# A change to a kernel

A Trainium2 kernel in Tile. Each change is traced through the code before it is run; then its result is given, and at the end why.

## The inputs

From the reference program:

~~~python
D_MODEL = 1024
BATCH = 1
SEQ = 1024
DEPTH = 1
D_MIX = D_MODEL
D_RWKV = D_MIX // 2
D_CONV = D_MIX - D_RWKV
HEAD_DIM = 64
N_RWKV_HEADS = D_RWKV // HEAD_DIM
N_CONV_GROUPS = D_CONV // HEAD_DIM
W_LORA = 32
A_LORA = 32
V_LORA = 32
G_LORA = 96
CONV_WIDTH = 31
FFN_CONV_WIDTH = 3
D_FF = 2816
GLU_COLS = 2 * D_CONV
RWKV_COLS = 3 * D_RWKV + W_LORA + A_LORA + G_LORA
COLS_FIRST = GLU_COLS + RWKV_COLS
COLS_REST = COLS_FIRST + V_LORA
RMS_EPS = 1e-6
LN_EPS = 1e-5
GN_EPS = 64e-5
kernel_name = "rwkv7_conformer_hymba_convffn_trunk"
_drawn_inputs = setup_inputs
def setup_inputs(seed: int = 0) -> dict:
    key = jax.random.key(seed)
    ks = iter(jax.random.split(key, 40))
    f32 = jnp.float32
    def nrm(shape, scale):
        return jax.random.normal(next(ks), shape, f32) * scale
    def unif(shape, lo, hi):
        return jax.random.uniform(next(ks), shape, f32, lo, hi)
    L, Lr = DEPTH, DEPTH - 1
    return {
        "x": nrm((BATCH, SEQ, D_MODEL), 1.0),
        "w_in_first": nrm((D_MODEL, COLS_FIRST), D_MODEL ** -0.5),
        "mu_first": unif((RWKV_COLS,), 0.0, 1.0),
        "w_in_rest": nrm((Lr, D_MODEL, COLS_REST), D_MODEL ** -0.5),
        "mu_rest": unif((Lr, RWKV_COLS + V_LORA), 0.0, 1.0),
        "vres_v0": nrm((Lr, D_RWKV), 0.5),
        "vres_up": nrm((Lr, V_LORA, D_RWKV), 0.1),
        "decay_w0": unif((L, D_RWKV), -6.0, 1.0),
        "decay_up": nrm((L, W_LORA, D_RWKV), 0.1),
        "iclr_a0": nrm((L, D_RWKV), 0.5),
        "iclr_up": nrm((L, A_LORA, D_RWKV), 0.1),
        "gate_up": nrm((L, G_LORA, D_RWKV), G_LORA ** -0.5),
        "k_k": 0.85 + nrm((L, D_RWKV), 0.05),
        "k_a": 1.0 + nrm((L, D_RWKV), 0.05),
        "r_k": nrm((L, N_RWKV_HEADS, HEAD_DIM), 0.1),
        "lnx_g": 1.0 + nrm((L, D_RWKV), 0.05),
        "lnx_b": nrm((L, D_RWKV), 0.01),
        "cconv_w": nrm((L, CONV_WIDTH, D_CONV), CONV_WIDTH ** -0.5),
        "cconv_b": nrm((L, D_CONV), 0.01),
        "cln_g": 1.0 + nrm((L, D_CONV), 0.05),
        "cln_b": nrm((L, D_CONV), 0.01),
        "w_out": nrm((L, D_MIX, D_MODEL), D_MIX ** -0.5),
        "norm_pre_mix": 1.0 + nrm((L, D_MODEL), 0.05),
        "norm_post_mix": 1.0 + nrm((L, D_MODEL), 0.05),
        "norm_pre_ffn": 1.0 + nrm((L, D_MODEL), 0.05),
        "norm_post_ffn": 1.0 + nrm((L, D_MODEL), 0.05),
        "ffn_up": nrm((L, D_MODEL, 2 * D_FF), D_MODEL ** -0.5),
        "ffn_conv_w": nrm((L, FFN_CONV_WIDTH, 2 * D_FF), FFN_CONV_WIDTH ** -0.5),
        "ffn_conv_b": nrm((L, 2 * D_FF), 0.01),
        "ffn_down": nrm((L, D_FF, D_MODEL), D_FF ** -0.5),
    }
def setup_inputs(seed=0):
    import zlib
    import numpy as np
    out = dict(_drawn_inputs(seed))
    spreads = {}
    factors = {'decay_up': 3.732, 'lnx_b': 8.0, 'cconv_b': 4.803, 'cln_b': 8.0, 'ffn_conv_b': 7.022}
    for name, (base, spread) in spreads.items():
        noise = np.random.default_rng([zlib.crc32(name.encode()), seed]).standard_normal(out[name].shape)
        drawn = base * np.exp(spread * noise) if base else spread * noise
        out[name] = __import__('jax').numpy.asarray(drawn.astype(out[name].dtype))
    for name, factor in factors.items():
        out[name] = (out[name] * factor).astype(out[name].dtype)
    return out
~~~

## The kernel

This version passes the check below.

~~~python
import math
from contextlib import ExitStack, contextmanager
from types import SimpleNamespace
import numpy as np
import concourse.bacc as bacc
import concourse.bass as bass
import concourse.mybir as mybir
import concourse.tile as tile
from concourse.bass_utils import run_bass_kernel_spmd
F32 = mybir.dt.float32
F32R = mybir.dt.float32r
BF16 = mybir.dt.bfloat16
AF = mybir.ActivationFunctionType
ALU = mybir.AluOpType
AX = mybir.AxisListType
PSUM = bass.MemoryType.PSUM
DRAM = bass.MemoryType.DRAM
P = 128
SEQ = 1024
D = 1024
KT = D // P
HALF = 512
QUARTER = 256
CH = 64
NCH = QUARTER // CH
NH = 8
D_RWKV = 512
D_CONV = 512
W_LORA = 32
A_LORA = 32
G_LORA = 96
CONV_W = 31
D_FF = 2816
FT = D_FF // P
GLU = 2 * D_CONV
RMS_EPS = 1e-6
LN_EPS = 1e-5
GN_EPS = 64e-5
DECAY = math.exp(-0.5)
POOL_LO = 0
WB = (2, 2, 2)
BUFS = {"rk": 4, "v": 2, "wa": 1, "gd": 1, "pt": 6, "l8": 5, "d": 1, "cb": 5, "r": 3,
        "bvg": 2, "y": 1, "mixr": 1, "co": 6, "c": 4, "cacc": 1, "t2": 2}
PRIO = {"rwkv": 1000, "norm": 200000, "conv": 300000, "proj": 400000}
PARAMS = [
    ("mu_r", 4), ("mu_k", 4), ("mu_v", 4), ("mu_wa", 1), ("mu_g", 1),
    ("k_k", 4), ("k_a", 4), ("r_k", 4), ("lnx_g", 4), ("lnx_b", 4),
    ("w0", 4), ("a0", 4), ("cb", 4), ("cln_g", 4), ("cln_b", 4),
    ("pre_mix", 8), ("pre_ffn", 8), ("cw", 4 * CONV_W),
    ("fw", 3 * 2 * FT), ("fb", 2 * FT),
]
POFF = {}
_o = 0
for _n, _c in PARAMS:
    POFF[_n] = _o
    _o += _c
NPAR = _o
CONSTS = [("ident", 128), ("blk", 128), ("mask", 65), ("scan", 256)]
COFF = {}
_o = 0
for _n, _c in CONSTS:
    COFF[_n] = (_o, _o + _c)
    _o += _c
NCONST = _o
def constants():
    c = np.zeros((P, NCONST), np.float32)
    def put(name, v):
        c[:, COFF[name][0]:COFF[name][1]] = v
    i = np.arange(P)
    put("ident", np.eye(P))
    put("blk", (i[:, None] // 64) == (i[None, :] // 64))
    put("mask", (i[:, None] % CH) <= np.arange(-1, CH)[None, :])
    put("scan", (np.arange(QUARTER) % CH != 0)[None, :])
    return c
class Trunk:
    def __init__(self, ctx, tc, a):
        self.ctx, self.tc, self.nc, self.a = ctx, tc, tc.nc, a
        self.at = dict(PRIO)
        self.n = self.nw = 0
        self.pool_lo = 0
    def nm(self, s):
        self.n += 1
        return f"{s}_{self.n}"
    @contextmanager
    def stream(self, name):
        old, self.tc.cur_priority = self.tc.cur_priority, self.at[name]
        yield
        self.at[name], self.tc.cur_priority = self.tc.cur_priority, old
    def bank(self, tag="pb"):
        return self.psum.tile([P, 512], F32, tag=tag, bufs=self.banks[tag], name=self.nm(tag))
    def tl(self, tag, shape, dt=F32):
        return self.mix.tile(shape, dt, tag=tag, bufs=BUFS[tag], name=self.nm(tag))
    def par(self, name, j, n=P):
        c = POFF[name] + j
        return self.params[:n, c:c + 1]
    def con(self, name):
        return self.const[:, COFF[name][0]:COFF[name][1]]
    def mm(self, out, lhsT, rhs, start=True, stop=True, skip=False):
        return self.nc.tensor.matmul(out, lhsT, rhs, start=start, stop=stop, skip_group_check=skip)
    def after(self, i, first):
        self.tc.add_manual_dep(
            i.ins, first.ins.name,
            mybir.DependencyInfo(mybir.DependencyClass.NoSync, mybir.DependencyReason.DATA),
            reason="the bank's first matmul clears it")
    def transpose(self, out, in_, n=P):
        self.nc.tensor.transpose(out, in_, self.con("ident")[:n, :n])
    def rstd(self, out, ssum, scale, eps, tag="var"):
        n = out.shape[1]
        v = self.small.tile([P, 8], F32, tag=tag, name=self.nm("var"))
        self.nc.vector.tensor_scalar(v[:, :n], ssum, scale, eps, ALU.mult, ALU.add)
        self.nc.gpsimd.tensor_tensor(out, v[:, :n], self.mhalf[:, :n], ALU.pow)
    def split(self, hi, lo, src, pool=False):
        self.nc.scalar.copy(hi, src)
        eng = self.nc.gpsimd if pool else self.nc.vector
        eng.tensor_tensor(lo, src, hi.bitcast(F32), ALU.subtract)
    def weight(self, src, shape):
        with self.tc.high_priority():
            raw = self.wp.tile(shape, F32, tag="wr", bufs=WB[0], name=self.nm("wr"))
            self.nc.sync.dma_start(raw, src)
            hi = self.wp.tile(shape, F32R, tag="wh", bufs=WB[1], name=self.nm("wh"))
            lo = self.wp.tile(shape, F32R, tag="wl", bufs=WB[2], name=self.nm("wl"))
            self.nw += 1
            self.split(hi, lo, raw, self.nw % 4 < self.pool_lo)
        return hi, lo
    def setup(self):
        nc, tc, ctx, a = self.nc, self.tc, self.ctx, self.a
        pool = lambda name, **kw: ctx.enter_context(tc.tile_pool(name=name, bufs=1, **kw))
        self.cp = pool("const")
        self.small = ctx.enter_context(tc.tile_pool(name="small", bufs=6))
        self.wp = ctx.enter_context(tc.tile_pool(name="wp", bufs=1))
        self.hp = ctx.enter_context(tc.tile_pool(name="hp", bufs=2 * KT))
        self.dp = pool("dram", space=DRAM)
        cp = self.cp
        self.params = cp.tile([P, NPAR], F32, name="params")
        nc.sync.dma_start(self.params, a["params"])
        self.const = cp.tile([P, NCONST], F32, name="const")
        nc.sync.dma_start(self.const, a["consts"])
        self.mhalf = cp.tile([P, 8], F32, name="mhalf")
        nc.gpsimd.memset(self.mhalf, -0.5)
        self.mixd = self.dp.tile([SEQ, D], F32, name="mixd")
        self.x1d = self.dp.tile([SEQ, D], F32, name="x1d")
        self.ssq = cp.tile([P, 8, 4], F32, name="ssq")
    def setup_mixer(self, ctx):
        nc, tc, a = self.nc, self.tc, self.a
        pool = lambda name, bufs=1: ctx.enter_context(tc.tile_pool(name=name, bufs=bufs))
        cp = pool("mconst")
        self.mix = pool("mix")
        self.psum = ctx.enter_context(tc.tile_pool(name="psum", bufs=1, space=PSUM))
        self.banks = {"pb": 2, "pn": 1, "pe": 2}
        self.xs = [self.psum.tile([P, 512], F32, name=f"xs{g}") for g in range(2)]
        self.Y = self.psum.tile([P, 512], F32, name="Y")
        self.lora = cp.tile([P, 2, D_RWKV], F32, name="lora")
        nc.sync.dma_start(self.lora, a["lora"])
        n = POFF["k_k"]
        self.omu = cp.tile([P, n], F32, name="omu")
        nc.vector.tensor_scalar(self.omu, self.params[:, :n], -1.0, 1.0, ALU.mult, ALU.add)
        ka = POFF["k_a"]
        self.hw0 = cp.tile([P, 8], F32, name="hw0")
        nc.vector.tensor_scalar(self.hw0, self.params[:, POFF["w0"]:POFF["w0"] + 8], 0.5, None, ALU.mult)
        self.ka = cp.tile([P, 8], F32, name="ka")
        ka = self.params[:, POFF["k_a"]:POFF["k_a"] + 4]
        nc.vector.tensor_scalar(self.ka[:, 0:4], ka, 0.5, None, ALU.mult)
        nc.vector.tensor_scalar(self.ka[:, 4:8], ka, -0.5, 1.0, ALU.mult, ALU.add)
        self.hcw = cp.tile([P, 4 * CONV_W], F32, name="hcw")
        nc.vector.tensor_scalar(self.hcw, self.params[:, POFF["cw"]:POFF["cw"] + 4 * CONV_W], 0.5, None, ALU.mult)
        self.carry = cp.tile([P, n], F32, name="carry")
        self.ccarry = cp.tile([P, 4, CONV_W - 1], F32, name="ccarry")
    def channels(self, rows, gname, hs, toks):
        nc = self.nc
        n = len(rows) * P
        per = 512 // n
        for k0 in range(0, KT, per):
            ps = self.bank("pn")
            for i in range(per):
                k = k0 + i
                for t, row in enumerate(rows):
                    o = (k % 4) * P
                    self.transpose(ps[:, i * n + t * P:i * n + (t + 1) * P], row[k // 4][:, o:o + P])
            for i in range(per):
                g = self.par(gname, k0 + i)
                hi, lo = hs[k0 + i]
                pv = ps[:, i * n:(i + 1) * n]
                nc.scalar.activation(hi[:, toks], pv, AF.Copy, scale=g)
                nc.vector.scalar_tensor_tensor(lo[:, toks], pv, g, hi[:, toks].bitcast(F32), ALU.mult, ALU.subtract)
    def pairs(self, what):
        return [tuple(self.hp.tile([P, HALF], F32R, tag="h", name=self.nm(what)) for _ in range(2))
                for _ in range(KT)]
    def norm_rows(self, h, rows):
        nc = self.nc
        for t, row in enumerate(rows):
            rs = slice(h * HALF + t * P, h * HALF + (t + 1) * P)
            ss = self.small.tile([P, 4], F32, tag="ss", name=self.nm("ss"))
            for j in range(2):
                nc.sync.dma_start(row[j], self.a["x"][rs, j * 512:(j + 1) * 512])
                junk = self.tl("pt", [P, 512])
                nc.scalar.activation(junk, row[j], AF.Square, accum_out=ss[:, j:j + 1])
            nc.vector.tensor_tensor(ss[:, 2:3], ss[:, 0:1], ss[:, 1:2], ALU.add)
            self.rstd(ss[:, 3:4], ss[:, 2:3], 1.0 / D, RMS_EPS)
            for j in range(2):
                nc.scalar.activation(row[j], row[j], AF.Copy, scale=ss[:, 3:4])
    def project(self, src, m, hs):
        ps = self.bank()
        for j in range(2):
            wh, wl = self.weight(src[j], [P, 4, m])
            for kk in range(4):
                hi, lo = hs[4 * j + kk]
                first, last = j == 0 and kk == 0, j == 1 and kk == 3
                self.mm(ps[:m], wh[:, kk], hi, start=first, stop=False)
                self.mm(ps[:m], wh[:, kk], lo, start=False, stop=False)
                self.mm(ps[:m], wl[:, kk], hi, start=False, stop=last)
        return ps
    def shift(self, ps, out, mu, h, n=P):
        nc = self.nc
        m = self.params[:n, mu:mu + 1]
        with self.tc.high_priority():
            nc.scalar.activation(out, ps[:n], AF.Copy, scale=self.omu[:n, mu:mu + 1])
            if h == 1:
                nc.vector.scalar_tensor_tensor(
                    out[:, 0:1], self.carry[:n, mu:mu + 1], m, out[:, 0:1], ALU.mult, ALU.add)
            else:
                nc.vector.tensor_copy(self.carry[:n, mu:mu + 1], ps[:n, HALF - 1:HALF])
            nc.vector.scalar_tensor_tensor(
                out[:, 1:], ps[:n, :HALF - 1], m, out[:, 1:], ALU.mult, ALU.add)
    def wa_in(self, h, hs, st):
        nc = self.nc
        ps = self.project(self.a["w_wa"], 64, hs)
        wa = self.tl("wa", [64, HALF])
        self.shift(ps, wa, POFF["mu_wa"], h, 64)
        nc.scalar.activation(wa[:W_LORA], wa[:W_LORA], AF.Tanh)
        st["wa"] = wa
    def gate_in(self, h, hs, st):
        nc = self.nc
        ps = self.project(self.a["w_g"], G_LORA, hs)
        g = self.tl("gd", [G_LORA, HALF])
        self.shift(ps, g, POFF["mu_g"], h, G_LORA)
        nc.scalar.activation(g, g, AF.Tanh, scale=0.5)
        nc.vector.tensor_scalar(g, g, 0.5, 0.5, ALU.mult, ALU.add)
        st["g"] = g
    def rkv_in(self, h, hs, st, name):
        name, pp = name
        j = "rkv".index(name)
        t = self.tl("v" if name == "v" else "rk", [P, 2, HALF])
        for l in range(2):
            i = 4 * j + 2 * pp + l
            self.shift(self.project(self.a["w_in"][i], P, hs), t[:, l], POFF["mu_r"] + i, h)
        st[name, pp] = t
    def glu_in(self, h, hs, st, i):
        nc, a = self.nc, self.a
        ps2 = self.project(a["w_in"][16 + i], P, hs)
        c = self.tl("c", [P, CONV_W - 1 + HALF])
        with self.tc.high_priority():
            nc.scalar.activation(c[:, CONV_W - 1:], ps2, AF.Tanh, scale=0.5)
        ps1 = self.project(a["w_in"][12 + i], P, hs)
        if h == 0:
            nc.gpsimd.memset(c[:, :CONV_W - 1], 0.0)
        else:
            nc.gpsimd.tensor_copy(c[:, :CONV_W - 1], self.ccarry[:, i])
        with self.tc.high_priority():
            nc.vector.scalar_tensor_tensor(c[:, CONV_W - 1:], c[:, CONV_W - 1:], 1.0, ps1, ALU.add, ALU.mult)
        if h == 0:
            nc.gpsimd.tensor_copy(self.ccarry[:, i], c[:, HALF:])
        st["c", i] = c
    def conv(self, st, i):
        nc = self.nc
        c, co = st["c", i], self.tl("co", [P, HALF])
        st["co", i] = co
        w = lambda j: self.hcw[:, i * CONV_W + j:i * CONV_W + j + 1]
        nc.scalar.activation(co, c[:, :HALF], AF.Identity, scale=w(0), bias=self.par("cb", i))
        for j in range(1, CONV_W):
            nc.vector.scalar_tensor_tensor(co, c[:, j:j + HALF], w(j), co, ALU.mult, ALU.add)
    def conv_norm(self, st):
        nc = self.nc
        co = [st["co", i] for i in range(4)]
        for t in range(4):
            sl = slice(t * P, (t + 1) * P)
            ps = self.bank("pn")
            for i in range(4):
                self.transpose(ps[:, i * P:(i + 1) * P], co[i][:, sl])
            bs = self.small.tile([P, 6], F32, tag="cs", name=self.nm("bs"))
            nc.vector.bn_stats(bs, ps)
            mv = self.small.tile([P, 4], F32, tag="cs", name=self.nm("mv"))
            nc.vector.bn_aggr(mv[:, 0:2], bs)
            self.rstd(mv[:, 2:3], mv[:, 1:2], 1.0, LN_EPS, "cv")
            xn = self.tl("t2", [P, D_CONV])
            nc.vector.tensor_scalar(xn, ps, mv[:, 0:1], mv[:, 2:3], ALU.subtract, ALU.mult)
            ps = self.bank("pn")
            for i in range(4):
                self.transpose(ps[:, i * P:(i + 1) * P], xn[:, i * P:(i + 1) * P])
            for i in range(4):
                nc.scalar.activation(co[i][:, sl], ps[:, i * P:(i + 1) * P], AF.Silu,
                                     bias=self.par("cln_b", i), scale=self.par("cln_g", i))
    def elementwise(self, q, st):
        nc = self.nc
        off = (q % 2) * QUARTER
        tok = slice(off, off + QUARTER)
        w3 = lambda t: t.rearrange("p l (c t) -> p l c t", c=NCH)
        flat = lambda t: t.rearrange("p l t -> p (l t)")
        temp = lambda: self.tl("pt", [P, 2, QUARTER])
        halves = [slice(l * QUARTER, (l + 1) * QUARTER) for l in range(2)]
        w = SimpleNamespace(off=off, st=st, GD=[], bon=[], R=[], CB=[], bv=[])
        w.GE = self.small.tile([P, NCH, NH], F32, tag="GE", bufs=2, name=self.nm("GE"))
        w.AR, w.BK = (self.tl("l8", [P, 4, NCH, 2, CH]) for _ in range(2))
        kks = []
        for pp in range(2):
            k, kk = st["k", pp][:, :, tok], temp()
            ss = self.bank("pe")
            for l in range(2):
                nc.scalar.activation(kk[:, l], k[:, l], AF.Square, scale=self.par("k_k", 2 * pp + l))
            self.mm(ss, self.con("blk"), flat(kk))
            nc.vector.tensor_scalar(flat(kk), ss, 1e-24, None, ALU.max)
            kks.append(kk)
        for kk in kks:
            nc.scalar.activation(kk, kk, AF.Ln)
        for kk in kks:
            nc.scalar.activation(kk, kk, AF.Exp, scale=-0.5)
        for pp in range(2):
            r, k = (st[n, pp][:, :, tok] for n in "rk")
            ar, bk = w.AR[:, 2 * pp:2 * pp + 2], w.BK[:, 2 * pp:2 * pp + 2]
            kk, sg, aa, e = kks[pp], temp(), temp(), temp()
            wf, av = self.bank("pe"), self.bank("pe")
            for l in range(2):
                p = 2 * pp + l
                cs = slice(p * P, (p + 1) * P)
                so = halves[l]
                self.mm(wf[:, so], self.lora[:W_LORA, 0, cs], st["wa"][:W_LORA, tok])
                self.mm(av[:, so], self.lora[W_LORA:64, 0, cs], st["wa"][W_LORA:, tok])
                nc.scalar.activation(sg[:, l], wf[:, so], AF.Tanh, bias=self.hw0[:, p:p + 1], scale=0.5)
                nc.scalar.activation(aa[:, l], av[:, so], AF.Tanh, bias=self.hw0[:, 4 + p:5 + p], scale=0.5)
            nc.vector.tensor_scalar(flat(sg), flat(sg), 1.0, None, ALU.add)
            for l in range(2):
                nc.vector.tensor_tensor_scan(sg[:, l], self.con("scan"), sg[:, l], 0.0, ALU.mult, ALU.add)
                nc.vector.scalar_tensor_tensor(kk[:, l], k[:, l], self.par("k_k", 2 * pp + l), kk[:, l],
                                               ALU.mult, ALU.mult)
            nc.scalar.activation(e, sg, AF.Exp, scale=-0.5 * DECAY)
            nc.scalar.activation(sg, sg, AF.Exp, scale=0.5 * DECAY)
            nc.vector.tensor_tensor(ar[:, :, :, 0, 1:], w3(kk)[:, :, :, 1:], w3(e)[:, :, :, :CH - 1], ALU.mult)
            nc.gpsimd.tensor_copy(ar[:, :, :, 0, 0:1], w3(kk)[:, :, :, 0:1])
            nc.vector.tensor_tensor(ar[:, :, :, 1, :], w3(r), w3(e), ALU.mult)
            gd = self.small.tile([P, 2 * NCH], F32, tag="gd", bufs=4, name=self.nm("gd"))
            last = w3(e)[:, :, :, CH - 1]
            nc.scalar.copy(gd.rearrange("p (l c) -> p l c", l=2), last)
            for hd in range(2):
                nc.scalar.copy(w.GE[64:128, :, 4 * pp + hd:4 * pp + hd + 3:2],
                               last[64 * hd:64 * hd + 64].rearrange("p l c -> p c l"))
            nc.vector.scalar_tensor_tensor(flat(kk), flat(aa), 1.0, flat(kk), ALU.add, ALU.mult)
            nc.vector.scalar_tensor_tensor(bk[:, :, :, 1, :], w3(kk), -0.5, w3(sg), ALU.mult, ALU.mult)
            for l in range(2):
                p = 2 * pp + l
                nc.scalar.activation(aa[:, l], aa[:, l], AF.Identity,
                                     bias=self.ka[:, 4 + p:5 + p], scale=self.ka[:, p:p + 1])
            nc.vector.tensor_tensor(aa, aa, k, ALU.mult)
            nc.vector.tensor_tensor(bk[:, :, :, 0, :], w3(aa), w3(sg), ALU.mult)
            for l in range(2):
                nc.vector.scalar_tensor_tensor(aa[:, l], r[:, l], self.par("r_k", 2 * pp + l), aa[:, l],
                                               ALU.mult, ALU.mult)
            w.GD.append(gd)
            w.bon.append(aa)
        return w
    def scores(self, w, j):
        nc = self.nc
        AR, BK = w.AR, w.BK
        if j == 0:
            w.L = self.tl("l8", [P, NCH * NH, CH])
        Lq = w.L
        mask = lambda o: self.con("mask")[:, o:o + CH].unsqueeze(1).broadcast_to([P, 4, CH])
        for c in (2 * j, 2 * j + 1):
            CB = self.tl("cb", [P, NH, 2, CH])
            w.CB.append(CB)
            for hd in range(2):
                hp = slice(64 * hd, 64 * hd + 64)
                ps = self.bank("pe")
                for p in range(4):
                    self.mm(ps[:, p * P:(p + 1) * P], BK[hp, p, c].rearrange("p a t -> p (a t)"),
                            AR[hp, p, c].rearrange("p a t -> p (a t)"))
                pv = ps.rearrange("p (u a t) -> p u a t", u=4, a=2)
                us = slice(c * NH + hd, (c + 1) * NH, 2)
                nc.vector.tensor_tensor(Lq[:, us], pv[:, :, 0], mask(0), ALU.mult)
                nc.vector.tensor_tensor(CB[:, hd::2, 0], pv[:, :, 1], mask(1), ALU.mult)
    def keys(self, w):
        nc = self.nc
        for pp in range(2):
            bv = w.BK[:, 2 * pp:2 * pp + 2].rearrange("p l c a t -> p (l c) (a t)")
            ge = w.GD[pp].unsqueeze(2).broadcast_to([P, 2 * NCH, 2 * CH])
            nc.vector.tensor_tensor(bv, bv, ge, ALU.mult)
        for c in range(NCH):
            ps = self.bank("pe")
            for p in range(4):
                self.transpose(ps[:, p * P:(p + 1) * P], w.BK[:, p, c].rearrange("p a t -> p (a t)"))
            nc.scalar.copy(w.CB[c][:, :, 1], ps.rearrange("p (h t) -> p h t", h=NH))
    def bonus(self, w):
        nc = self.nc
        st, off = w.st, w.off
        for j in range(2):
            bo = self.bank("pe")
            b = self.tl("bvg", [P, 4, P])
            for pp in range(2):
                self.mm(bo[:, pp * 256:(pp + 1) * 256], self.con("blk"), w.bon[pp][:, :, j * P:(j + 1) * P])
            for pp in range(2):
                nc.vector.tensor_tensor(b[:, 2 * pp:2 * pp + 2],
                                        bo[:, pp * 256:(pp + 1) * 256].rearrange("p (l t) -> p l t", l=2),
                                        st["v", pp][:, :, off + j * P:off + (j + 1) * P], ALU.mult)
            w.bv.append(b)
    def inverses(self, w):
        nc = self.nc
        Lq = w.L
        w.D = Dq = self.tl("d", [P, 32, 32])
        for b in range(2):
            s = slice(64 + 32 * b, 96 + 32 * b)
            w.mark = nc.vector.transpose(Dq[s], Lq[s, :, 32 * b:32 * b + 32].rearrange("p u t -> p t u"))
        dv = Dq[64:128]
        nc.gpsimd.memset(dv.rearrange("p i j -> p (i j)")[:, ::33], 1.0)
        for j in range(1, 31):
            n = 31 - j
            tmp = self.small.tile([P, 256], F32, tag="sub", bufs=1, name=self.nm("sub"))
            tv = tmp[64:128, :n * j].rearrange("p (i c) -> p i c", i=n)
            nc.gpsimd.tensor_tensor(tv, dv[:, j + 1:, j:j + 1].broadcast_to([64, n, j]),
                                    dv[:, j:j + 1, :j].broadcast_to([64, n, j]), ALU.mult)
            nc.gpsimd.tensor_tensor(dv[:, j + 1:, :j], dv[:, j + 1:, :j], tv, ALU.add)
    def merge(self, w):
        nc = self.nc
        Lq, Dq = w.L, w.D
        w.RT = RT = self.tl("l8", [P, NCH * NH, CH])
        nc.gpsimd.memset(RT[32:64, :, 0:32], 0.0)
        for b in range(2):
            s = slice(64 + 32 * b, 96 + 32 * b)
            o = slice(32 * b, 32 * b + 32)
            nc.vector.transpose(RT[o, :, o].rearrange("p u i -> p i u"), Dq[s])
        nc.vector.transpose(RT[64:96, :, 0:32].rearrange("p u j -> p j u"), Dq[64:96].rearrange("p i j -> p j i"))
        for hf in range(2):
            ps = self.bank("pe")
            for u in range(16):
                g = 16 * hf + u
                self.mm(ps[32:64, u * 32:(u + 1) * 32], Lq[64:96, g, 32:64], RT[64:96, g, 0:32])
            nc.scalar.copy(Dq[32:64, 16 * hf:16 * hf + 16], ps[32:64].rearrange("p (u t) -> p u t", u=16))
            ps = self.bank("pe")
            for u in range(16):
                g = 16 * hf + u
                self.mm(ps[0:32, u * 32:(u + 1) * 32], Dq[32:64, g], RT[32:64, g, 32:64])
            nc.scalar.copy(RT[0:32, 16 * hf:16 * hf + 16, 32:64], ps[0:32].rearrange("p (u t) -> p u t", u=16))
        lv = Lq.rearrange("p (c q d) t -> p d q c t", c=NCH, q=4)
        rv = RT.rearrange("p (c q d) t -> p d q c t", c=NCH, q=4)
        for hd in range(2):
            hp = slice(64 * hd, 64 * hd + 64)
            for l in range(2):
                ls = slice(2 * l, 2 * l + 2)
                nc.scalar.copy(lv[64:128, hd, ls], w.AR[hp, ls, :, 0])
                nc.scalar.copy(rv[64:128, hd, ls], w.AR[hp, ls, :, 1])
    def values(self, w, c):
        R = w.R[c]
        ps = self.bank("pe")
        for p in range(4):
            self.transpose(ps[0:64, p * P:(p + 1) * P],
                           w.st["v", p // 2][:, p % 2, w.off + c * CH:w.off + (c + 1) * CH])
        self.nc.scalar.copy(R[0:64], ps[0:64].rearrange("p (h t) -> p h t", h=NH))
    def recurrence(self, w, c, mixr, last):
        nc = self.nc
        Lq, RT, R, CB, Y = w.L, w.RT, w.R[c], w.CB[c], self.Y
        yr = slice(64 * (c % 2), 64 * (c % 2) + 64)
        heads = lambda t: t.rearrange("p (h t) -> p h t", t=CH)
        if not last:
            nxt = self.tl("r", [P, NH, CH])
            if c == NCH - 1:
                self.R = nxt
            else:
                w.R.append(nxt)
        first = None
        for g in range(2):
            hs = range(4 * g, 4 * g + 4)
            gs = slice(4 * g, 4 * g + 4)
            xs = self.xs[g]
            o = lambda h, b=0: slice(b + (h % 4) * CH, b + (h % 4 + 1) * CH)
            for h in hs:
                self.mm(xs[0:64, o(h)], Lq[:, c * NH + h], R[:, h])
            for h in hs:
                i = self.mm(Y[yr, h * CH:(h + 1) * CH], RT[64:128, c * NH + h], R[64:128, h],
                            start=first is None, stop=False, skip=True)
                if first is None:
                    first = i
                else:
                    self.after(i, first)
            XG = self.small.tile([P, 4, CH], F32, tag="XG", bufs=2, name=self.nm("XG"))
            nc.scalar.copy(XG[0:64], heads(xs[0:64, 0:256]))
            if not last:
                nc.gpsimd.tensor_tensor(XG[64:128], R[64:128, gs],
                                        w.GE[64:128, c, gs].unsqueeze(2).broadcast_to([64, 4, CH]), ALU.mult)
            for h in hs:
                self.mm(xs[64:128, o(h)], RT[0:64, c * NH + h], XG[0:64, h % 4])
            nc.scalar.copy(R[64:128, gs], heads(xs[64:128, 0:256]))
            if not last:
                for h in hs:
                    self.mm(xs[64:128, o(h, 256)], CB[:, h, 1], R[:, h])
                nc.vector.tensor_tensor(nxt[64:128, gs], heads(xs[64:128, 256:512]), XG[64:128], ALU.add)
            for h in hs:
                self.mm(Y[yr, h * CH:(h + 1) * CH], CB[:, h, 0], R[:, h], start=False, stop=True, skip=True)
        if c % 2 == 0:
            return
        j = c // 2
        y = self.tl("y", [P, NH, CH])
        nc.scalar.copy(y, heads(Y))
        y2 = self.bank("pe")
        s = self.small.tile([P, 3, NH], F32, tag="gn", name=self.nm("gn"), bufs=3)
        bc = lambda t: t.unsqueeze(2).broadcast_to([P, NH, CH])
        nc.vector.tensor_reduce(s[:, 0], y, AX.X, ALU.add)
        nc.vector.tensor_scalar(s[:, 0], s[:, 0], -1.0 / CH, None, ALU.mult)
        nc.vector.tensor_tensor(y, y, bc(s[:, 0]), ALU.add)
        nc.scalar.activation(heads(y2), y, AF.Square)
        nc.vector.tensor_reduce(s[:, 1], heads(y2), AX.X, ALU.add)
        self.rstd(s[:, 2], s[:, 1], 1.0 / CH, GN_EPS, "gv")
        nc.vector.tensor_tensor(y, y, bc(s[:, 2]), ALU.mult)
        ps, gp = self.bank("pe"), self.bank("pe")
        yv = y.rearrange("p h t -> p (h t)")
        ts = slice(w.off + j * P, w.off + (j + 1) * P)
        for p in range(4):
            o = slice(p * P, (p + 1) * P)
            self.transpose(ps[:, o], yv[:, o])
        for p in range(4):
            o = slice(p * P, (p + 1) * P)
            self.mm(gp[:, o], self.lora[:G_LORA, 1, o], w.st["g"][:, ts])
        ms = mixr[:, :, ts]
        for p in range(4):
            nc.scalar.activation(ms[:, p], ps[:, p * P:(p + 1) * P], AF.Identity,
                                 bias=self.par("lnx_b", p), scale=self.par("lnx_g", p))
        nc.vector.tensor_tensor(ms, ms, w.bv[j], ALU.add)
        nc.vector.tensor_tensor(ms, ms, gp.rearrange("p (a t) -> p a t", a=4), ALU.mult)
    def rows_project(self, acts, src, nk, tags, evac):
        for ch in range(2):
            pss = [self.bank(t) for t in tags]
            for k in range(nk):
                wh, wl = self.weight(src[ch, k], [P, 512])
                hi, lo = acts[k]
                for t in range(4):
                    s = slice(t * P, (t + 1) * P)
                    self.mm(pss[t], hi[:, s], wh, start=k == 0, stop=False)
                    self.mm(pss[t], hi[:, s], wl, start=False, stop=False)
                    self.mm(pss[t], lo[:, s], wh, start=False, stop=k == nk - 1)
            for t in range(4):
                evac(t, ch, pss[t])
    def w_out(self, h, mixr, co):
        nc = self.nc
        if h == 0:
            acts = self.pairs("m")
        else:
            acts = []
            for tags in (("l8", "l8"), ("l8", "l8")):
                two = [self.tl(n, [P, 4, HALF], F32R) for n in tags]
                acts += [tuple(b[:, k] for b in two) for k in range(4)]
        for k in range(KT):
            self.split(*acts[k], mixr[:, k] if k < 4 else co[k - 4])
        def evac(ch, pss):
            for b, ps in enumerate(pss):
                o = self.tl("t2", [P, 512])
                with self.tc.high_priority():
                    nc.vector.tensor_copy(o, ps)
                    for t in range(2):
                        tt = 4 * h + 2 * b + t
                        c = slice(t * 256, (t + 1) * 256)
                        nc.scalar.activation(ps[:, c], ps[:, c], AF.Square, accum_out=self.ssq[:, tt, ch:ch + 1])
                r = h * HALF + b * 256
                nc.sync.dma_start(
                    self.mixd[r:r + 256, ch * 256:(ch + 1) * 256].rearrange("(t p) c -> p t c", t=2),
                    o.rearrange("p (t c) -> p t c", t=2))
        for ch in range(4):
            pss = [self.bank(), self.bank()]
            first = [None, None]
            for k2 in range(KT // 2):
                wh, wl = self.weight(self.a["w_out"][ch, k2], [P, 2, 256])
                for kk in range(2):
                    k = 2 * k2 + kk
                    hi, lo = acts[k]
                    for t in range(4):
                        s = slice(t * P, (t + 1) * P)
                        out = pss[t // 2][:, (t % 2) * 256:(t % 2 + 1) * 256]
                        start = k == 0 and t % 2 == 0
                        i = self.mm(out, hi[:, s], wh[:, kk], start=start, stop=False, skip=True)
                        if start:
                            first = i
                        elif k == 0:
                            self.after(i, first)
                        self.mm(out, hi[:, s], wl[:, kk], start=False, stop=False, skip=True)
                        self.mm(out, lo[:, s], wh[:, kk], start=False, stop=k == KT - 1, skip=True)
            evac(ch, pss)
    def setup_ffn(self, ctx):
        nc, tc = self.nc, self.tc
        pool = lambda name, bufs=1: ctx.enter_context(tc.tile_pool(name=name, bufs=bufs))
        cp = pool("fconst")
        self.psum = ctx.enter_context(tc.tile_pool(name="psum2", bufs=1, space=PSUM))
        self.banks = {"pb": 6, "pn": 2}
        self.rowp = pool("rowp")
        self.ap = pool("actp", 2 * FT)
        self.hbp = pool("hbp", 4)
        self.f2p = pool("f2p", 5)
        self.post_mix, self.post_ffn = (cp.tile([P, D], F32, name=n) for n in ("post_mix", "post_ffn"))
        nc.sync.dma_start(self.post_mix, self.a["post_mix"].broadcast_to([P, D]))
        nc.sync.dma_start(self.post_ffn, self.a["post_ffn"].broadcast_to([P, D]))
        self.fcarry = cp.tile([P, 2 * FT, 2], F32, name="fcarry")
        self.fss = cp.tile([P, 8, 2], F32, name="fss")
    def row(self, tag, n):
        return self.rowp.tile([P, D], F32, tag=tag, bufs=n, name=self.nm(tag))
    def norm_ffn(self, h, row, post):
        nc = self.nc
        hs = self.pairs("f")
        for tp in range(2):
            rows = []
            for t in range(2):
                tt = 4 * h + 2 * tp + t
                rs = slice(tt * P, (tt + 1) * P)
                m, x = row(), row()
                nc.sync.dma_start(m, self.mixd[rs])
                nc.sync.dma_start(x, self.a["x"][rs])
                s = self.small.tile([P, 4], F32, tag="ss", name=self.nm("ss"))
                nc.vector.tensor_reduce(s[:, 0:1], self.ssq[:, tt], AX.X, ALU.add)
                self.rstd(s[:, 1:2], s[:, 0:1], 1.0 / D, RMS_EPS)
                nc.vector.scalar_tensor_tensor(m, m, s[:, 1:2], post, ALU.mult, ALU.mult)
                nc.vector.tensor_tensor(x, x, m, ALU.add)
                nc.sync.dma_start(self.x1d[rs], x)
                nc.scalar.activation(m, x, AF.Square, accum_out=s[:, 2:3])
                self.rstd(s[:, 3:4], s[:, 2:3], 1.0 / D, RMS_EPS)
                nc.scalar.activation(m, x, AF.Copy, scale=s[:, 3:4])
                rows.append((m[:, :512], m[:, 512:]))
            self.channels(rows, "pre_ffn", hs, slice(tp * 256, (tp + 1) * 256))
        return hs
    def ffn_up(self, h, hs):
        nc, a = self.nc, self.a
        acts = []
        for i in range(FT):
            accs = []
            for br in range(2):
                ch = br * FT + i
                ps = self.project(a["ffn_up"][ch], P, hs)
                hb = self.hbp.tile([P, 2 + HALF], F32, tag="hb", name=self.nm("hb"))
                with self.tc.high_priority():
                    nc.scalar.copy(hb[:, 2:], ps)
                if h == 0:
                    nc.gpsimd.memset(hb[:, :2], 0.0)
                    nc.gpsimd.tensor_copy(self.fcarry[:, ch], hb[:, HALF:])
                else:
                    nc.gpsimd.tensor_copy(hb[:, :2], self.fcarry[:, ch])
                acc = self.f2p.tile([P, HALF], F32, tag="f2", name=self.nm("acc"))
                w = lambda j: self.par("fw", j * 2 * FT + ch)
                if br == 0:
                    nc.vector.tensor_scalar(acc, hb[:, :HALF], w(0), self.par("fb", ch), ALU.mult, ALU.add)
                    for j in (1, 2):
                        nc.vector.scalar_tensor_tensor(acc, hb[:, j:j + HALF], w(j), acc, ALU.mult, ALU.add)
                else:
                    tmp = self.f2p.tile([P, HALF], F32, tag="f2", name=self.nm("tmp"))
                    nc.gpsimd.tensor_scalar(acc, hb[:, :HALF], w(0), self.par("fb", ch), ALU.mult, ALU.add)
                    for j in (1, 2):
                        nc.gpsimd.tensor_scalar(tmp, hb[:, j:j + HALF], w(j), None, ALU.mult)
                        nc.gpsimd.tensor_tensor(acc, acc, tmp, ALU.add)
                accs.append(acc)
            nc.scalar.activation(accs[0], accs[0], AF.Gelu_apprx_tanh)
            nc.vector.tensor_tensor(accs[0], accs[0], accs[1], ALU.mult)
            hi = self.ap.tile([P, HALF], F32R, tag="act", name=self.nm("ahi"))
            lo = self.ap.tile([P, HALF], F32R, tag="act", name=self.nm("alo"))
            self.split(hi, lo, accs[0])
            acts.append((hi, lo))
        return acts
    def ffn_down(self, h, acts):
        nc = self.nc
        rows = [None] * 4
        def evac(t, ch, ps):
            tt = 4 * h + t
            rs = slice(tt * P, (tt + 1) * P)
            if ch == 0:
                rows[t] = self.row("row", 5)
            f = rows[t]
            cs = slice(ch * 512, (ch + 1) * 512)
            with self.tc.high_priority():
                nc.vector.tensor_copy(f[:, cs], ps)
                nc.scalar.activation(ps, ps, AF.Square, accum_out=self.fss[:, tt, ch:ch + 1])
            if ch == 0:
                return
            s = self.small.tile([P, 2], F32, tag="ss", name=self.nm("ss"))
            nc.vector.tensor_tensor(s[:, 0:1], self.fss[:, tt, 0:1], self.fss[:, tt, 1:2], ALU.add)
            self.rstd(s[:, 1:2], s[:, 0:1], 1.0 / D, RMS_EPS)
            x = self.row("row", 5)
            nc.sync.dma_start(x, self.x1d[rs])
            nc.vector.scalar_tensor_tensor(f, f, s[:, 1:2], self.post_ffn, ALU.mult, ALU.mult)
            nc.vector.tensor_tensor(x, x, f, ALU.add)
            nc.sync.dma_start(self.a["out"][rs], x)
        self.rows_project(acts, self.a["ffn_down"], FT, ("pb",) * 4, evac)
    def run(self):
        self.setup()
        sts = [{}, {}]
        with ExitStack() as ctx:
            self.setup_mixer(ctx)
            self.pool_lo = POOL_LO
            h0 = self.mixer(sts)
            self.pool_lo = 0
        with ExitStack() as ctx:
            self.setup_ffn(ctx)
            acts = self.ffn_up(0, h0)
            h1 = self.norm_ffn(1, lambda: self.row("nrow", 4), self.post_mix)
            self.ffn_down(0, acts)
            acts = self.ffn_up(1, h1)
            self.ffn_down(1, acts)
    def mixer(self, sts):
        nc = self.nc
        W = [None] * 4
        mixes = [None] * 2
        def project(h, hs, names):
            with self.stream("proj"):
                for n in names.split():
                    if n == "w":
                        self.wa_in(h, hs, sts[h])
                    elif n == "g":
                        self.gate_in(h, hs, sts[h])
                    elif n[0] == "u":
                        self.glu_in(h, hs, sts[h], int(n[1]))
                    else:
                        self.rkv_in(h, hs, sts[h], (n[0], int(n[1])))
        def elementwise(q):
            with self.stream("rwkv"):
                W[q] = self.elementwise(q, sts[q // 2])
        def chunk(q, c):
            with self.stream("rwkv"):
                if c == 0:
                    W[q].R.append(self.R)
                self.values(W[q], c)
                self.recurrence(W[q], c, mixes[q // 2], q == 3 and c == NCH - 1)
        def step(fn, q, *args):
            if q < 4:
                with self.stream("rwkv"):
                    fn(W[q], *args)
        def prepare(q, chain=True):
            if q:
                chunk(q - 1, 0)
            if q < 4:
                elementwise(q)
            if q:
                chunk(q - 1, 1)
            step(self.scores, q, 0)
            if q:
                chunk(q - 1, 2)
            step(self.scores, q, 1)
            step(self.inverses, q)
            step(self.keys, q)
            if q:
                chunk(q - 1, 3)
            step(self.merge, q)
        def conv(h, tiles, q):
            with self.stream("conv"), self.tc.issue_after(W[q].mark.ins):
                for i in tiles:
                    self.conv(sts[h], i)
        def conv_norm(h):
            with self.stream("conv"):
                self.conv_norm(sts[h])
        def channels(rows, hs):
            with self.stream("norm"):
                self.channels(rows, "pre_mix", hs, slice(0, HALF))
        cut = lambda t: (t[:, :512], t[:, 512:])
        with self.stream("norm"):
            two = [self.tl("l8", [P, 2, D]) for _ in range(2)]
            rows = [cut(two[t // 2][:, t % 2]) for t in range(4)]
            self.norm_rows(0, rows)
        hs = self.pairs("h")
        channels(rows, hs)
        self.R = self.tl("r", [P, NH, CH])
        nc.vector.memset(self.R[64:128], 0.0)
        project(0, hs, "k0 k1 w r0 r1")
        with self.stream("norm"):
            two = self.tl("mixr", [P, 2, D])
            rows = [cut(two[:, t]) for t in range(2)]
            rows += [cut(self.tl("cb", [P, D])), tuple(self.tl("co", [P, 512]) for _ in range(2))]
            self.norm_rows(1, rows)
        prepare(0)
        project(0, hs, "v0 v1 g u0 u1")
        conv(0, (0, 1), 0)
        project(0, hs, "u2 u3")
        hs = self.pairs("h")
        channels(rows, hs)
        step(self.bonus, 0)
        mixes[0] = self.tl("mixr", [P, 4, HALF])
        prepare(1)
        conv(0, (2, 3), 1)
        conv_norm(0)
        project(1, hs, "k0 u0 k1 u1 r0 u2 r1 u3 w")
        step(self.bonus, 1)
        prepare(2)
        conv(1, (0, 1), 2)
        project(1, hs, "v0 v1 g")
        step(self.bonus, 2)
        with self.stream("proj"):
            self.w_out(0, mixes[0], [sts[0]["co", i] for i in range(4)])
        mixes[1] = self.tl("mixr", [P, 4, HALF])
        prepare(3)
        conv(1, (2, 3), 3)
        conv_norm(1)
        step(self.bonus, 3)
        with self.stream("norm"):
            post = self.tl("v", [P, D])
            nc.sync.dma_start(post, self.a["post_mix"].broadcast_to([P, D]))
            h0 = self.norm_ffn(0, lambda: self.tl("rk", [P, D]), post)
        prepare(4)
        with self.stream("proj"):
            self.w_out(1, mixes[1], [sts[1]["co", i] for i in range(4)])
        return h0
def pack(ins):
    f = lambda n: np.asarray(ins[n], np.float32)
    out = {}
    out["x"] = f("x").reshape(SEQ, D)
    w = f("w_in_first")
    def kmajor(cols):
        m = cols.shape[1]
        return np.ascontiguousarray(cols.reshape(2, 4, P, m).transpose(0, 2, 1, 3))
    q0 = GLU
    starts = [q0 + i * P for i in range(12)] + [i * P for i in range(8)]
    out["w_in"] = np.stack([kmajor(w[:, s:s + P]) for s in starts])
    o3 = q0 + 3 * D_RWKV
    out["w_wa"] = kmajor(w[:, o3:o3 + W_LORA + A_LORA])
    out["w_g"] = kmajor(w[:, o3 + W_LORA + A_LORA:])
    lora = np.zeros((P, 2, D_RWKV), np.float32)
    lora[:W_LORA, 0] = f("decay_up")[0]
    lora[W_LORA:W_LORA + A_LORA, 0] = f("iclr_up")[0]
    lora[:G_LORA, 1] = f("gate_up")[0]
    out["lora"] = lora
    def rows(m, nk):
        return np.ascontiguousarray(m.reshape(nk, P, 2, 512).transpose(2, 0, 1, 3))
    out["w_out"] = np.ascontiguousarray(
        f("w_out")[0].reshape(KT // 2, 2, P, 4, 256).transpose(3, 0, 2, 1, 4))
    out["ffn_down"] = rows(f("ffn_down")[0], FT)
    up = f("ffn_up")[0]
    out["ffn_up"] = np.ascontiguousarray(up.reshape(2, 4, P, 2 * FT, P).transpose(3, 0, 2, 1, 4))
    mu = f("mu_first")
    def pad(v):
        r = np.zeros(P, np.float32)
        r[:v.size] = v
        return r
    o = 3 * D_RWKV
    vals = {
        "mu_r": mu[:512], "mu_k": mu[512:1024], "mu_v": mu[1024:1536],
        "mu_wa": pad(mu[o:o + 64]), "mu_g": pad(mu[o + 64:]),
        "k_k": f("k_k")[0], "k_a": f("k_a")[0], "r_k": f("r_k")[0].reshape(-1),
        "lnx_g": f("lnx_g")[0], "lnx_b": f("lnx_b")[0], "w0": f("decay_w0")[0], "a0": f("iclr_a0")[0],
        "cb": f("cconv_b")[0], "cln_g": f("cln_g")[0], "cln_b": f("cln_b")[0],
        "pre_mix": f("norm_pre_mix")[0], "pre_ffn": f("norm_pre_ffn")[0],
        "cw": f("cconv_w")[0].reshape(CONV_W, 4, P).transpose(1, 0, 2).reshape(-1),
        "fw": f("ffn_conv_w")[0].reshape(-1), "fb": f("ffn_conv_b")[0],
    }
    out["params"] = np.ascontiguousarray(
        np.concatenate([vals[n].reshape(c, P) for n, c in PARAMS]).T)
    out["consts"] = constants()
    out["post_mix"] = f("norm_post_mix")
    out["post_ffn"] = f("norm_post_ffn")
    return out
def build(nc, arrays):
    a = {n: nc.dram_tensor(n, v.shape, F32, kind="ExternalInput").ap() for n, v in arrays.items()}
    a["out"] = nc.dram_tensor("out", (SEQ, D), F32, kind="ExternalOutput").ap()
    with tile.TileContext(nc, schedule_with_timeline_sim=True) as tc, ExitStack() as ctx:
        Trunk(ctx, tc, a).run()
def kernel(**inputs):
    arrays = pack(inputs)
    nc = bacc.Bacc("TRN2", target_bir_lowering=False, num_devices=1)
    build(nc, arrays)
    res = run_bass_kernel_spmd(nc, [arrays], core_ids=[0])
    return np.asarray(res.results[0]["out"]).reshape(np.shape(inputs["x"]))
~~~

## The check

Each version is built for the chip and then run in the instruction-level simulator with its race detector on. The run must end, and the outputs must be finite and agree with the reference within bounds. A version can fail by a data race, a semaphore race, a deadlock, NaN or inf, wrong values, a read of memory that it has not written, or a refusal by the build. The simulator fills memory that was never written with NaN and refuses most reads of bytes that still belong to an earlier tile. Tile gives a tile its slot at its first write; tiles of one tag take their slots in the order in which the code first writes them, while other ready work may be reordered; a deadlock over slots is found when the kernel is built.

## Change 1, to the kernel above

~~~diff
--- before.py
+++ after.py
@@ -39,7 +39,7 @@
 DECAY = math.exp(-0.5)
 POOL_LO = 0
 WB = (2, 2, 2)
-BUFS = {"rk": 4, "v": 2, "wa": 1, "gd": 1, "pt": 6, "l8": 5, "d": 1, "cb": 5, "r": 3,
+BUFS = {"rk": 4, "v": 2, "wa": 1, "gd": 1, "pt": 7, "l8": 5, "d": 1, "cb": 5, "r": 3,
         "bvg": 2, "y": 1, "mixr": 1, "co": 6, "c": 4, "cacc": 1, "t2": 2}
 PRIO = {"rwkv": 1000, "norm": 200000, "conv": 300000, "proj": 400000}
 PARAMS = [
@@ -126,7 +126,7 @@
         nc, tc, ctx, a = self.nc, self.tc, self.ctx, self.a
         pool = lambda name, **kw: ctx.enter_context(tc.tile_pool(name=name, bufs=1, **kw))
         self.cp = pool("const")
-        self.small = ctx.enter_context(tc.tile_pool(name="small", bufs=6))
+        self.small = ctx.enter_context(tc.tile_pool(name="small", bufs=4))
         self.wp = ctx.enter_context(tc.tile_pool(name="wp", bufs=1))
         self.hp = ctx.enter_context(tc.tile_pool(name="hp", bufs=2 * KT))
         self.dp = pool("dram", space=DRAM)
@@ -161,8 +161,8 @@
         ka = self.params[:, POFF["k_a"]:POFF["k_a"] + 4]
         nc.vector.tensor_scalar(self.ka[:, 0:4], ka, 0.5, None, ALU.mult)
         nc.vector.tensor_scalar(self.ka[:, 4:8], ka, -0.5, 1.0, ALU.mult, ALU.add)
-        self.hcw = cp.tile([P, 4 * CONV_W], F32, name="hcw")
-        nc.vector.tensor_scalar(self.hcw, self.params[:, POFF["cw"]:POFF["cw"] + 4 * CONV_W], 0.5, None, ALU.mult)
+        cw = self.params[:, POFF["cw"]:POFF["cw"] + 4 * CONV_W]
+        nc.vector.tensor_scalar(cw, cw, 0.5, None, ALU.mult)
         self.carry = cp.tile([P, n], F32, name="carry")
         self.ccarry = cp.tile([P, 4, CONV_W - 1], F32, name="ccarry")
     def channels(self, rows, gname, hs, toks):
@@ -264,7 +264,7 @@
         nc = self.nc
         c, co = st["c", i], self.tl("co", [P, HALF])
         st["co", i] = co
-        w = lambda j: self.hcw[:, i * CONV_W + j:i * CONV_W + j + 1]
+        w = lambda j: self.par("cw", i * CONV_W + j)
         nc.scalar.activation(co, c[:, :HALF], AF.Identity, scale=w(0), bias=self.par("cb", i))
         for j in range(1, CONV_W):
             nc.vector.scalar_tensor_tensor(co, c[:, j:j + HALF], w(j), co, ALU.mult, ALU.add)
@@ -722,22 +722,18 @@
             if q < 4:
                 with self.stream("rwkv"):
                     fn(W[q], *args)
-        def prepare(q, chain=True):
+        def prepare(q):
             if q:
                 chunk(q - 1, 0)
-            if q < 4:
-                elementwise(q)
+            step(self.scores, q, 0)
             if q:
                 chunk(q - 1, 1)
-            step(self.scores, q, 0)
-            if q:
-                chunk(q - 1, 2)
             step(self.scores, q, 1)
             step(self.inverses, q)
             step(self.keys, q)
             if q:
+                chunk(q - 1, 2)
                 chunk(q - 1, 3)
-            step(self.merge, q)
         def conv(h, tiles, q):
             with self.stream("conv"), self.tc.issue_after(W[q].mark.ins):
                 for i in tiles:
@@ -763,6 +759,7 @@
             rows = [cut(two[:, t]) for t in range(2)]
             rows += [cut(self.tl("cb", [P, D])), tuple(self.tl("co", [P, 512]) for _ in range(2))]
             self.norm_rows(1, rows)
+        elementwise(0)
         prepare(0)
         project(0, hs, "v0 v1 g u0 u1")
         conv(0, (0, 1), 0)
@@ -770,14 +767,20 @@
         hs = self.pairs("h")
         channels(rows, hs)
         step(self.bonus, 0)
+        elementwise(1)
+        step(self.merge, 0)
         mixes[0] = self.tl("mixr", [P, 4, HALF])
         prepare(1)
         conv(0, (2, 3), 1)
         conv_norm(0)
-        project(1, hs, "k0 u0 k1 u1 r0 u2 r1 u3 w")
         step(self.bonus, 1)
+        step(self.merge, 1)
+        project(1, hs, "k0 k1 w u0 r0 u1 r1 u2 u3")
+        elementwise(2)
         prepare(2)
         conv(1, (0, 1), 2)
+        elementwise(3)
+        step(self.merge, 2)
         project(1, hs, "v0 v1 g")
         step(self.bonus, 2)
         with self.stream("proj"):
@@ -787,6 +790,7 @@
         conv(1, (2, 3), 3)
         conv_norm(1)
         step(self.bonus, 3)
+        step(self.merge, 3)
         with self.stream("norm"):
             post = self.tl("v", [P, D])
             nc.sync.dma_start(post, self.a["post_mix"].broadcast_to([P, D]))
~~~

### Trace

1. The hunks, in order.
 - `BUFS`: tag `pt` goes from 6 to 7 slots of 2048 B.
 - `small` default `bufs` 6 to 4: tags `var`, `ss`, `cs`, `cv`, `gv`.
 - `hcw` is dropped; the `cw` columns of `params` are halved in place.
 - `conv` reads its taps through `self.par("cw", ...)`.
 - `prepare(q)`: `elementwise` and `merge` leave; `scores` and `keys` move up relative to `chunk(q - 1, c)`. Tags `cb`, `l8`, `d`, PSUM tag `pe`.
 - `mixer`: explicit `elementwise(0..3)` and `merge(0..3)`; `project(1, ...)` is reordered and comes after `bonus(1)` and `merge(1)`. Tags `pt`, `l8`, `rk`, `c`, `wa`.

2. Space in bytes per partition, as the total is near the limit. `mix`: rk 16384, v 8192, wa 2048, gd 2048, pt 14336, l8 40960, d 4096, cb 20480, r 6144, bvg 4096, y 2048, mixr 8192, co 12288, c 8672, t2 4096 = 154080. `hp` is 32768 and `wp` 12288. `const` is 1480 + 2308 + 32 + 128 = 3948, `mconst` without `hcw` 4096 + 56 + 32 + 32 + 56 + 480 = 4752, and `small` about 4288. The sum is 212124. The Trainium skill's SBUF page gives about 208 KiB usable. It fits by about 700 bytes, and rounding tiles to 32 bytes adds only about 200.

3. Is `cw` used elsewhere unhalved? Only `conv` reads it. The in-place `tensor_scalar(cw, cw, 0.5, ...)` uses full overlap on one tile, after the `params` DMA; Tile tracks both dependencies. `w(0)` as an activation scale and `w(j)` as a vector scalar are [P, 1] SBUF columns as before, and `i * CONV_W + j` indexes identically.

4. Do four slots suffice in `small`? `conv_norm` writes `bs` then `mv` per trip, and each dies in its trip; `rstd` holds one `var`. Each `norm_rows` row has one `ss`. Code order always leaves a free slot.

5. Tag `pt`, 7 slots. `elementwise(3)` now runs in the code before `bonus(2)`, so `w.bon` of quarter 2 (two `aa`) is live. With pp = 0: 2 + two `kk` + `sg, aa, e` = 7. With pp = 1, `kk0`, `sg0`, `e0` are dead: 2 + `kk1` + `aa0` + three = 7. The raise to 7 is exactly what this needs. For quarters 1 and 2 the previous `bonus` precedes.

6. Tag `l8`, 5 slots. After `prepare(0)`: AR0, BK0, L0; `elementwise(1)` adds AR1, BK1 = 5. RT0 in `merge(0)` is the sixth, but BK0's last read is `self.transpose(..., w.BK[:, p, c]...)` in `keys(0)`, so its slot is free. `merge(0)` ends AR0, whose slot L1 takes: L0, RT0, AR1, BK1, L1 = 5. Quarter 2: L1, RT1, AR2, BK2, L2 = 5. `elementwise(3)` comes after `chunk(1, 3)`, so AR2, L2, AR3, BK3, RT2 = 5. No shortage.

7. Other tags. `d` has one slot: D1 is written after `merge(0)` in the code and D3 after `merge(2)`. `GE` has two: GE2 follows `chunk(0, 3)`, and GE3 follows `chunk(1, 3)`. `rk` and `wa` of half 1 follow `elementwise(1)`. `elementwise(2)` and `elementwise(3)` find `k0 k1 w r0 r1` already projected. `W[q].mark` is set by `inverses` inside `prepare(q)` before each `conv`.

8. Tag `cb`, 5 slots, in `prepare(1)`. The quarter-0 tiles CB0[0..3] are live, since `recurrence` reads `CB[:, h, 1]` and `CB[:, h, 0]` for its own c. The `cb` tile used for rows was consumed by the second `channels`, earlier in code.
 - `chunk(0, 0)` ends CB0[0]: 3 live.
 - `scores(1, 0)` writes CB1[0], CB1[1]: 5 live.
 - `chunk(0, 1)` ends CB0[1]: 4 live.
 - `scores(1, 1)`, c = 2, writes CB1[2]: 5 live.
 - c = 3 writes CB1[3] by `nc.vector.tensor_tensor(CB[:, hd::2, 0], ...)`: a sixth tile, with CB0[2], CB0[3], CB1[0], CB1[1], CB1[2] holding all five slots.
 In the old order `chunk(q - 1, 2)` stood between the two `scores` calls, which gave 1 + 4 = 5.

9. Could the scheduler run `chunk(0, 2)` first, to free CB0[2]? Its dependence on data is no obstacle, but `values(W[0], 2)` does `ps = self.bank("pe")`, and `self.banks` gives `pe` two banks. Tiles of a tag are first written in code order. Ahead of that bank stand the two of `scores(1, 1)` at c = 3 and the four of `keys(1)`.
 - At c = 3, hd = 0: the matmuls fill one `pe` bank. It is released only after both vector reads, and the second of these writes CB1[3], which has no slot.
 - hd = 1: the second `pe` bank is filled likewise, and its read into `CB[:, hd::2, 0]` waits for the same tile.
 - `keys(1)` at c = 0 then needs a `pe` bank and finds neither free; `values(0, 2)` is behind it.

10. Does any other path free CB0[2]? Its last readers are the `CB[:, h, 1]` and `CB[:, h, 0]` matmuls of `recurrence(W[0], 2, ...)`, whose `R[:, h]` includes `R[0:64]`, written only by `values`. CB0[3] needs `chunk(0, 3)`, later still. CB1[0..2] need chunks of quarter 1. So CB1[3] waits for CB0[2], which waits for `values(0, 2)`, which waits for `pe` banks held until CB1[3] is written. Even with a spare `pe` bank, `keys(1)` copies into `w.CB[3][:, :, 1]` before the chunk's bank turn, so the cycle is hard to avoid by reordering.

11. The remaining places, briefly. `bvg` two slots: `bonus(1)` follows `chunk(0, 3)`. `c` four slots: the half-1 `u` projections wait on the half-0 convs, whose mark precedes them. `v` of half 1 follows `chunk(1, 3)`. Nothing there fails sooner; `prepare(2)` and `prepare(3)` would repeat the `cb` count of six.

12. Weighing. The new `pt`, `l8` and `d` lifetimes hold, and the in-place taps are sound. The interleaving of `scores(q, 1)` ahead of `chunk(q - 1, 2)` needs six `cb` tiles with five slots, and the two `pe` banks close the cycle in quarter 1. This depends only on slot order, so it should be met on every schedule while the kernel is built, before any values are computed. The forecast is a deadlock over slots.

Verdict before the run: it deadlocks (chance of passing: 4 in 100).

### Result

The version deadlocked.

~~~text
DeadlockException: Deadlock detected!
Tile l8_458_2401 (needed by I-2402, InstMemset from kernel.py::423) is waiting for a slot of tag 'l8' of pool 'mix' (bufs=5); all of that tag's slots are held by l8_151_741, l8_328_1592, l8_329_1593, l8_346_1680, l8_356_1823.
Tile cb_376_1955 (needed by I-1962, InstTensorTensor from kernel.py::378) is waiting for a slot of tag 'cb' of pool 'mix' (bufs=5); all of that tag's slots are held by cb_158_772, cb_161_787, cb_357_1824, cb_360_1839, cb_373_1940.
Tile pe_410_2066 (needed by I-2067, InstMatmult from kernel.py::106) is waiting for a slot of tag 'pe' of pool 'psum' (bufs=2); all of that tag's slots are held by pe_377_1956, pe_378_1963.
Tile co_911_5203 (needed by I-5204, InstActivation from kernel.py::268) is waiting for a slot of tag 'co' of pool 'mix' (bufs=6); all of that tag's slots are held by co_267_1285, co_268_1317, co_428_2233, co_429_2265, co_686_3720, co_687_3752.
Tile v_712_3958 (needed by I-3996, InstActivation from kernel.py::216) is waiting for a slot of tag 'v' of pool 'mix' (bufs=2); all of that tag's slots are held by v_199_922, v_214_1003.
Tile pb_728_4040 (needed by I-4047, InstMatmult from kernel.py::99) is waiting for a slot of tag 'pb' of pool 'psum' (bufs=2); all of that tag's slots are held by pb_713_3959, pb_720_3999.
Tile wh_737_4083 (needed by I-4085, InstTensorCopy from kernel.py::113) is waiting for a slot of tag 'wh' of pool 'wp' (bufs=2); all of that tag's slots are held by wh_730_4043, wh_733_4061.
Tile wr_743_4121 (needed by I-4122, InstDMACopy from kernel.py::119) is waiting for a slot of tag 'wr' of pool 'wp' (bufs=2); all of that tag's slots are held by wr_736_4081, wr_739_4099.
If the tiles on a line above must be live at the same time, raise bufs= for their tag or give some of them another tag.
  line 858, in kernel: build(nc, arrays)
  line 853, in build: with tile.TileContext(nc, schedule_with_timeline_sim=True) as tc, ExitStack() as ctx:
~~~

## Trying a fix

Steps 8 to 10 found it: `cb_376_1955` is CB1[3], the sixth `cb` tile, and `pe_377_1956` and `pe_378_1963` are the two banks waiting on its writes. `chunk(q - 1, 2)` can go back before `scores(q, 1)`; a sixth slot of 4096 bytes would not fit beside the other pools as they are.

~~~diff
--- before.py
+++ after.py
@@ -729,9 +729,10 @@
             if q:
                 chunk(q - 1, 1)
+            if q:
+                chunk(q - 1, 2)
             step(self.scores, q, 1)
             step(self.inverses, q)
             step(self.keys, q)
             if q:
-                chunk(q - 1, 2)
                 chunk(q - 1, 3)
         def conv(h, tiles, q):
~~~

`chunk(q - 1, 2)` now leaves one old `cb` tile and two new ones before `scores(q, 1)` adds two: five in five slots, in quarters 1, 2 and 3. No space is added. `l8` stays at five, since `keys` still ends BK before `merge` writes RT. `pt` peaks at seven in `elementwise(3)`. The other waits in the message look downstream. The remaining risk is the SBUF total, within about 700 bytes of the limit, or a hidden later fault. Chance of passing: 88 in 100.

The patched version passed the check.

The run confirms the patch: the build ends and the check passes, though the patched version was not run on a chip. It cures the fault, because the old quarter now frees a third `cb` tile before the second `scores` call. It gives up the part of the change that put that call, `inverses` and `keys` ahead of chunk 2. The shared `prepare` mends quarters 2 and 3 too, so no other place needs mending.

## Why change 1 failed

The deciding rule is the check's: tiles of one tag are first written in the order of the code, so a write without a slot holds back the later tiles of its tag and whatever banks feed it. Before the change, `chunk(q - 1, 2)` stood between the two `scores` calls, so the first call found three free `cb` slots and the second found two.

On a chip. The build stops while the instructions are being ordered, so no program exists and nothing reaches a chip.

The trace in hindsight. The forecast was right. Step 8 decided it, by counting live `cb` tiles chunk by chunk up to the sixth; steps 9 and 10 closed the cycle through the two `pe` banks. The `l8` list in the message (L0, RT0, AR1, BK1, L1) is the five of step 6, and RT1 waits because `keys(1)`, the last reader of BK1, and `chunk(0, 3)`, the last reader of L0 and RT0, are both blocked. The failing run does not judge the later quarters. The patched version leaves the slot counts of the change as they were and passes, so the total fits and the repeats in `prepare(2)` and `prepare(3)` that step 11 names are gone.

To carry over. When a change moves the producer of the next stage ahead of a consumer of the previous one, count the live tiles of each shared tag call by call, and check whether the stalled writer holds slots, PSUM banks included, that the freeing consumer needs, or whether work blocked behind it comes ahead of that consumer in the first writes of a tag.
